# A change to a kernel

A Trainium2 kernel in raw Bass. Each change is traced through the code before it is run; then its result is given, and at the end why.

## The inputs

From the reference program:

~~~python
D_MODEL = 2048
BATCH = 1
SEQ = 512
DEPTH = 1
DEC_BATCH = 8
DEC_SEQ = 4
PAST_LEN = 4096
PAGE_SIZE = 128
HEAD_DIM = 128
N_META = 16
H_ATT = D_MODEL // 256
H_CONV = D_MODEL // 512
H_MLSTM = D_MODEL // 512
D_ATT = H_ATT * HEAD_DIM
D_CONV = H_CONV * HEAD_DIM
D_MLSTM = H_MLSTM * HEAD_DIM
D_MIX = D_ATT + D_CONV + D_MLSTM
CONV_WIDTH = 3
D_FF = 4 * D_MODEL
Q_BLOCK = 128
CHUNK = 128
D_IN = 3 * D_ATT + 3 * D_CONV + 4 * D_MLSTM + 2 * H_MLSTM
ALPHA = (2 * DEPTH) ** 0.25
BETA_INIT = (8 * DEPTH) ** -0.25
SB_SCALE = HEAD_DIM ** -0.5
SB_BIAS_INIT = -6.0
MLSTM_K_SCALE = HEAD_DIM ** -0.5
LN_EPS = 1e-5
RMS_EPS = 1e-6
kernel_name = 'hymba_sb_conv_mlstm_step'
_drawn_inputs = setup_inputs
def setup_inputs(seed: int = 0) -> dict:
    key = jax.random.key(seed)
    ks = jax.random.split(key, 23)
    f32 = jnp.float32
    n_pages = PAST_LEN // PAGE_SIZE
    n_phys = (DEC_BATCH * n_pages * 5) // 4
    def nrm(k, shape, scale=1.0):
        return jax.random.normal(k, shape, f32) * scale
    page_table = jax.random.permutation(ks[4], n_phys)[: DEC_BATCH * n_pages]
    page_table = page_table.reshape(DEC_BATCH, n_pages).astype(jnp.int32)
    return {
        'x_prompt': nrm(ks[0], (BATCH, SEQ, D_MODEL)),
        'x_sample': nrm(ks[1], (DEC_BATCH, DEC_SEQ, D_MODEL)),
        'cache_k': nrm(ks[2], (DEPTH, n_phys, PAGE_SIZE, H_ATT, HEAD_DIM)),
        'cache_v': nrm(ks[3], (DEPTH, n_phys, PAGE_SIZE, H_ATT, HEAD_DIM)),
        'page_table': page_table,
        'state_conv': nrm(ks[5], (DEPTH, DEC_BATCH, CONV_WIDTH - 1, D_CONV)),
        'state_C': nrm(ks[6], (DEPTH, DEC_BATCH, H_MLSTM, HEAD_DIM, HEAD_DIM), 0.1),
        'state_n': nrm(ks[7], (DEPTH, DEC_BATCH, H_MLSTM, HEAD_DIM), 0.1),
        'state_m': nrm(ks[8], (DEPTH, DEC_BATCH, H_MLSTM)),
        'meta_tokens': nrm(ks[9], (N_META, D_MODEL)),
        'w_in': nrm(ks[10], (DEPTH, D_MODEL, D_IN), D_MODEL ** -0.5),
        'sb_bias': SB_BIAS_INIT + nrm(ks[22], (DEPTH, H_ATT), 0.1),
        'conv_w': nrm(ks[11], (DEPTH, CONV_WIDTH, D_CONV), CONV_WIDTH ** -0.5),
        'b_i': nrm(ks[12], (DEPTH, H_MLSTM), 0.1),
        'b_f': 3.0 + nrm(ks[13], (DEPTH, H_MLSTM), 0.5),
        'g_mix': 1.0 + nrm(ks[14], (DEPTH, D_MIX), 0.05),
        'w_out': nrm(ks[15], (DEPTH, D_MIX, D_MODEL), BETA_INIT * D_MIX ** -0.5),
        'ln1_g': 1.0 + nrm(ks[16], (DEPTH, D_MODEL), 0.05),
        'ln1_b': nrm(ks[17], (DEPTH, D_MODEL), 0.02),
        'w_up': nrm(ks[18], (DEPTH, D_MODEL, D_FF), D_MODEL ** -0.5),
        'w_down': nrm(ks[19], (DEPTH, D_FF, D_MODEL), BETA_INIT * D_FF ** -0.5),
        'ln2_g': 1.0 + nrm(ks[20], (DEPTH, D_MODEL), 0.05),
        'ln2_b': nrm(ks[21], (DEPTH, D_MODEL), 0.02),
    }
def setup_inputs(seed=0):
    import zlib
    import numpy as np
    out = dict(_drawn_inputs(seed))
    spreads = {}
    factors = {'ln1_b': 2.687, 'ln2_b': 2.772}
    for name, (base, spread) in spreads.items():
        noise = np.random.default_rng([zlib.crc32(name.encode()), seed]).standard_normal(out[name].shape)
        drawn = base * np.exp(spread * noise) if base else spread * noise
        out[name] = __import__('jax').numpy.asarray(drawn.astype(out[name].dtype))
    for name, factor in factors.items():
        out[name] = (out[name] * factor).astype(out[name].dtype)
    return out
~~~

## The kernel

This version passes the check below. Parts that the changes do not touch are left out, as marked.

~~~python
import math
from contextlib import ExitStack
import concourse.bass as bass
from concourse import mybir
F32 = mybir.dt.float32
F32R = mybir.dt.float32r
I32 = mybir.dt.int32
ALU = mybir.AluOpType
ACT = mybir.ActivationFunctionType
P = 128
D = 2048
KT = D // P
KH = KT // 2
NMETA, SEQ = 16, 512
TP = NMETA + SEQ
NB, NQ = 8, 4
NS = NB * NQ
T = TP + NS
HALF = T // 2
NTT = 5
TAIL = T - 4 * P
TM = T - NMETA
HALF_M = TM // 2
TT = [(t * P, P if t < 4 else TAIL) for t in range(NTT)]
TTM = [(t * P, P if t < 4 else NS) for t in range(NTT)]
HA, HC, HM = 8, 4, 4
HD = 128
NPAGE, PAGE = 32, 128
# ... lines 29 to 35 left out
U_MQ, U_MK, U_MV, U_MO = (3 * HA + 3 * HC + i * HM for i in range(4))
U_GATE = U_MO + HM
COL_GATE = U_GATE * HD
class Chain:
    def __init__(self, eng, sem, base=0):
        self.eng, self.sem, self.base, self.n = eng, sem, base, 0
    def __call__(self, ins):
        self.n += 1
        ins.then_inc(self.sem, 1)
        self.eng.wait_ge(self.sem, self.base + self.n)
# ... lines 46 to 49 left out
def two(ap):
    return ap.rearrange("p (a b) -> p a b", a=2)
def page_of(eng, dram, pages, n):
    return bass.ds(eng.value_load(pages[0:1, bass.ds(n, 1)], min_val=0, max_val=dram["cache_k"].shape[1] - 1), 1)
# ... lines 54 to 58 left out
    return bass.AP(column.tensor, column.offset, [column.ap[0], [0, n]])
NSTEP = 8
NR = PAGE // 32
NJ = HA // 2
ROW = HA * HD
# ... lines 64 to 86 stand in the diff
def value_slot(m):
    return m % VR if m < LAST else (VR, VR + 1, 1, 2, 0)[(m - LAST) % (VR + EXTRA)]
def value_before(m):
    return next((n for n in range(m - 1, -1, -1) if value_slot(n) == value_slot(m)), None)
def value_fill(m):
    return 1 + sum(value_slot(n) == value_slot(m) for n in range(m))
def value_issue(m):
    n = value_before(m)
    return TAIL_SLOT - 2 if m in (LAST, LAST + 1) else (-1 if n is None else n // 2) + LAG
def without_meta(u):
    return u < U_K or U_BC <= u < U_CC or U_MQ <= u < U_MK or U_MO <= u < U_GATE
def half_columns(u, half):
# ... lines 99 to 106 stand in the diff
    keep["prj_sems"] = []
    RAW, WH, STAGE = 3, 3, 3
    XT = 4 * NTT
    with ExitStack() as ctx:
        def sb(name, shape, dt=F32):
            return ctx.enter_context(nc.sbuf_tensor("prj_" + name, shape, dt))
        def sem(name):
            keep["prj_sems"].append(nc.alloc_semaphore("prj_" + name))
            return keep["prj_sems"][-1]
        def ps(name, shape):
            return ctx.enter_context(nc.psum_tensor("prj_" + name, shape, F32))
        xh, xl = sb("xh", [P, KT, T], F32R), sb("xl", [P, KT, T], F32R)
        raw = [sb(f"raw{i}", [P, CK, 2 * P]) for i in range(RAW)]
        wh = [sb(f"wh{i}", [P, CK, 2 * P], F32R) for i in range(WH)]
        wl = [sb(f"wl{i}", [P, CK, 2 * P], F32R) for i in range(WH)]
        stage = [sb(f"stage{i}", [P, T]) for i in range(STAGE)]
# ... lines 123 to 127 left out
        fade, drop, enter = ig, lf, x1[:, 0:NS]
        small = spare[0:HM, 7 * T:7 * T + 96]
        cols = keep["cols"]
        b_col, e_col = (cols[:, i * NTT * HM:(i + 1) * NTT * HM].rearrange("p (t m) -> p t m", t=NTT) for i in range(2))
# ... lines 132 to 139 left out
        aT = base[:, 2 * NR * ROW:2 * NR * ROW + 1024].rearrange("p (s j w c) -> p s j w c", s=NSTEP, j=NJ, w=4)
# ... lines 141 to 143 left out
        page_of_row, lane, key_rows = (sb(x, [P, NB * NSTEP], I32) for x in ("page_of_row", "lane", "key_rows"))
        x_nat = [k_nat[t // 2][:, 2 * (t % 2):2 * (t % 2) + 2, :] for t in range(4)] + [v_nat[:, 0:2, :]]
        x_nat = [x.rearrange("p a n -> p (a n)") for x in x_nat]
        G = ps("G", [P, 4, 512])
        S = ps("S", [P, 2, 512])
        O, X = ps("O", [P, 512]), ps("X", [P, 512])
        BANKS = [G[:, i, :] for i in range(4)] + [S[:, 0, :], S[:, 1, :], O[:, :], X[:, :]]
        x_in = [sem(f"x_in{i}") for i in range(NTT)]
        raw_full = [sem(f"raw_full{i}") for i in range(RAW)]
        stored = [sem(f"stored{i}") for i in range(STAGE)]
        k_in = [sem(f"k_in{i}") for i in range(2)]
        v_in = [sem(f"v_in{i}") for i in range(VR)]
        (x_ps, xh_done, xl_done, scratch_out, hi_done, lo_done, unit0_done, chunk_done, evac_done, consts, small_in, pages_in,
         table_in, kt_done, q_done, qk_done, p_done, dve, a_done, aT_ps, aT_done, av_done, o_copied, oT_ps,
         o_taken, gate_in, gate_dve, gate_act, gate_ps, gate_out, att_in) = (sem(x) for x in (
             "x_ps xh_done xl_done scratch_out hi_done lo_done unit0_done chunk_done evac_done consts small_in pages_in "
             "table_in kt_done q_done qk_done p_done dve a_done aT_ps aT_done av_done o_copied oT_ps "
             "o_taken gate_in gate_dve gate_act gate_ps gate_out att_in").split())
        v_in += [sem(f"v_last{i}") for i in range(EXTRA)]
# ... lines 163 to 174 stand in the diff
                eng.wait_ge(lo_done, n - RAW + 1)
            if gate_chunk(n):
                k0 = 8 * (n - QCHUNK)
                src = w_in[:, k0:k0 + 8, COL_GATE + 8 - P:COL_GATE + 8]
# ... lines 179 to 185 stand in the diff
        def _(sp):
            meta, xp = dram["meta_tokens"], dram["x_prompt"][0]
            xs = dram["x_sample"].rearrange("b q d -> (b q) d")
            load_w(sp, 0)
            for t, (t0, r) in enumerate(TT):
                if t == 0:
                    sp.dma_start(x_nat[0][0:NMETA, :], meta).then_inc(x_in[0], 16)
                    sp.dma_start(x_nat[0][NMETA:P, :], xp[0:P - NMETA, :]).then_inc(x_in[0], 16)
                elif t < 4:
                    sp.dma_start(x_nat[t], xp[t0 - NMETA:t0 - NMETA + P, :]).then_inc(x_in[t], 16)
                else:
                    sp.dma_start(x_nat[4][0:NMETA, :], xp[SEQ - NMETA:SEQ, :]).then_inc(x_in[4], 16)
                    sp.dma_start(x_nat[4][NMETA:TAIL, :], xs).then_inc(x_in[4], 16)
            def load_v(m):
                if value_before(m) is not None:
                    sp.wait_ge(av_done, value_before(m) + 1)
                elif m >= LAST:
                    sp.wait_ge(kt_done, NB * NSTEP - 1)
                step, half = divmod(m, 2)
                b, s = divmod(step, NSTEP)
                for q in range(2):
                    src = dram["cache_v"][0][page_of(sp, dram, pages, b * NPAGE + 8 * (2 * half + q) + s)].rearrange("a t h d -> (a t) (h d)")
                    sp.dma_start(value(m, q), src).then_inc(v_in[value_slot(m)], 16)
            def load_gates():
                sp.wait_ge(qk_done, NB * NSTEP)
                is_stored(sp, U_GATE)
                gates = dram["prj_scratch"][U_GATE]
# ... lines 213 to 218 left out
            def load_heads():
                sp.wait_ge(kt_done, NB * NSTEP)
                sp.dma_start(bias8, every_partition(dram["sb_bias"], HA)).then_inc(att_in, 16)
                for h in range(2):
                    for j, u in enumerate((U_Q, U_K, U_V)):
                        is_stored(sp, u + h)
                        sp.dma_start(keep["heads"][h][j], dram["prj_scratch"][u + h]).then_inc(att_in, 16)
            for n in range(1, RAW):
                load_w(sp, n)
            sp.dma_start(pages[:, :], dram["page_table"].rearrange("(a b) n -> a (b n)", a=1)).then_inc(pages_in, 16)
# ... lines 229 to 235 stand in the diff
                if k == -QCHUNK:
                    sp.wait_ge(pages_in, 16)
# ... lines 238 to 245 stand in the diff
                    if value_issue(m) == k:
                        load_v(m)
                if k == TAIL_SLOT + 2:
                    load_heads()
# ... lines 250 to 253 left out
                sp.dma_start(dram["m_sample"][0].rearrange("b m -> m b"), small[:, 80:80 + NB]).then_inc(gate_out, 16)
            sp.wait_ge(gate_act, 3)
            sp.dma_start(dram["gate_scratch"][:, T:T + NS], enter).then_inc(gate_out, 16)
            sp.wait_ge(gate_out, 64)
# ... lines 258 to 264 stand in the diff
            G_.memset(ident[:, :], 0.0).then_inc(consts, 1)
            po.wait_ge(consts, 1)
            G_.affine_select(out=ident[:, :], in_=ident[:, :], compare_op=ALU.not_equal, fill=1.0, base=0,
                             pattern=[[-1, P]], channel_multiplier=1).then_inc(consts, 1)
# ... lines 269 to 274 left out
            for quarter in range(4):
                ins = G_.iota(lane[32 * quarter:32 * (quarter + 1), :], pattern=[[0, NB * NSTEP]], base=0, channel_multiplier=1)
# ... lines 277 to 283 left out
            with nc.allow_non_contiguous_dma("128 words"):
                bias = dram["sb_bias"]
                for j in range(NJ):
                    for w in range(4):
                        for g in range(2):
                            row = 32 * j + 8 * w + NQ * g
# ... lines 290 to 292 left out
            for n in range(NB * NSTEP):
                if n < 2:
                    po.wait_ge(chunk_done, 4 + 5 * n)
# ... lines 296 to 300 left out
            po.wait_ge(kt_done, NB * NSTEP)
# ... lines 302 to 312 left out
            G_.memset(mask_tail[0:NMETA, 512:TP], 1.0).then_inc(consts, 1)
# ... lines 314 to 316 left out
            G_.affine_select(out=mask_tail[:, 0:512], in_=mask_tail[:, 0:512], compare_op=ALU.is_ge, fill=0.0,
                             base=NMETA - 1, pattern=[[0, 512]], channel_multiplier=-1)
# ... lines 319 to 321 left out
        def _(pe):
            mm, tr = nc.tensor.matmul, nc.tensor.transpose
            pe.wait_ge(consts, 2)
            for t, (t0, r) in enumerate(TT):
                pe.wait_ge(x_in[t], 32 if t in (0, 4) else 16)
                for g in range(4):
# ... lines 328 to 330 left out
                        pe.wait_ge(xl_done, n - 7)
                    for k in range(4):
                        last = tr(BANKS[n % 8][:, k * r:(k + 1) * r], x_nat[t][0:r, (4 * g + k) * P:(4 * g + k + 1) * P],
                                  ident[0:r, 0:r])
# ... lines 335 to 365 stand in the diff
            def scores(k):
                b, s = divmod(k, NSTEP)
                pe.wait_ge(kt_done, k + 1)
                if s == 0:
# ... lines 370 to 378 left out
            def weigh(k):
                b, s = divmod(k, NSTEP)
# ... lines 381 to 383 left out
                for half in range(2):
                    m = 2 * k + half
                    pe.wait_ge(v_in[value_slot(m)], 32 * value_fill(m))
                    for q in range(2):
                        quarter = 2 * half + q
                        for j in range(NJ):
                            last = mm(O[32 * j:32 * j + 2 * NQ, 0:2 * HD], aT[:, s, j, quarter, :],
                                      value(m, q)[:, 2 * HD * j:2 * HD * (j + 1)],
                                      start=(s == 0 and quarter == 0), stop=(s == NSTEP - 1 and quarter == 3))
                    last.then_inc(av_done, 1)
            def turn(b, half):
                pe.wait_ge(a_done, b + 1)
                if b + half > 0:
                    pe.wait_ge(aT_done, 2 * b + half)
                if b > 1 and half == 0:
                    pe.wait_ge(o_taken, b - 1)
                for s in range(4):
                    last = tr(X[:, s * P:(s + 1) * P], prob[:, (4 * half + s) * P:(4 * half + s + 1) * P], ident[:, :])
                last.then_inc(aT_ps, 1)
# ... lines 403 to 408 left out
            def turn_gates():
                pe.wait_ge(p_done, 2 * NB)
                pe.wait_ge(gate_dve, 2)
                pe.wait_ge(gate_act, 3)
                for n, row in enumerate((gap, drop)):
                    for t, (t0, r) in enumerate(TT):
                        tr(S[0:r, 0, 64 * n + HM * t:64 * n + HM * (t + 1)], row[:, t0:t0 + r], ident[0:HM, 0:HM])
# ... lines 416 to 431 stand in the diff
                    turn_gates()
            turn_output(NB - 1)
        @block.scalar
        def _(ac):
            A = nc.scalar.activation
            def high(n):
                ac.wait_ge(raw_full[n % RAW], 16 * (n // RAW + 1))
                if n >= WH:
                    ac.wait_ge(chunk_done, n - WH + 1)
# ... lines 441 to 443 left out
            for x in stage:
                A(x[:, 0:NMETA], ident[:, 0:NMETA], ACT.Copy, scale=0.0)
            for n in range(XT):
                t, g = divmod(n, 4)
                t0, r = TT[t]
# ... lines 449 to 476 stand in the diff
                    ac.wait_ge(evac_done, HA)
                else:
                    ac.wait_ge(qk_done, NSTEP * b)
                for quarter in range(4):
                    for db in range(4):
                        out = qd[32 * quarter:32 * (quarter + 1), :, 0, db, 8 * quarter:8 * quarter + NQ]
                        row, j = out.ap[0], out.ap[1]
                        out = bass.AP(out.tensor, out.offset, [row, j, [4 * 32 + NQ, 2], [1, NQ]])
                        ins = A(out, qs[32 * db:32 * (db + 1), :, NQ * b:NQ * (b + 1)].rearrange("p (j g) q -> p j g q", g=2), ACT.Copy)
                ins.then_inc(q_done, 1)
            def probabilities(b, half):
                ac.wait_ge(qk_done, NSTEP * b + 4 * half + 4)
                if b == 0 and half == 0:
                    ac.wait_ge(small_in, 16 * 8 * NJ)
                if b > 0 and half == 0:
                    ac.wait_ge(aT_ps, 2 * b)
                A(prob[:, 512 * half:512 * (half + 1)].rearrange("p (s i r) -> p s r i", s=4, r=NR),
                  S[:, half, :].rearrange("p (s r i) -> p s r i", s=4, r=NR), ACT.Sigmoid, bias=brow[:, 0:1], scale=SCALE).then_inc(p_done, 1)
            def weights(b, half):
                ac.wait_ge(aT_ps, 2 * b + half + 1)
                if b > 0 and half == 0:
                    ac.wait_ge(av_done, 2 * NSTEP * b)
                A(aT[:, 4 * half:4 * half + 4, :, :, :].rearrange("p s j w c -> p (s j w c)"), X[:, :], ACT.Copy).then_inc(aT_done, 1)
            def output(b):
                ac.wait_ge(av_done, 2 * NSTEP * (b + 1))
                if b > 0:
                    ac.wait_ge(oT_ps, b)
                A(o_sb[:, :], O[:, 0:2 * HD], ACT.Copy).then_inc(o_copied, 1)
            loaded = RAW
            for k in range(-QCHUNK, NSLOT):
                b, s = divmod(k, NSTEP)
                late, turning = divmod(k - LAG, NSTEP)
                if s == 0 and 1 <= b <= NB:
# ... lines 510 to 532 stand in the diff
                if k == TAIL_SLOT + 3:
                    ac.wait_ge(gate_dve, 1)
                    A(lf, cf, ACT.Exp).then_inc(gate_act, 1)
                    ac.wait_ge(gate_act, 1)
                    A(x1, lf, ACT.Ln, bias=1.0).then_inc(gate_act, 1)
                if k == TAIL_SLOT + 4:
                    ac.wait_ge(gate_dve, 2)
                    A(drop, m_run, ACT.Exp, scale=-1.0)
                    A(enter, f[:, 0:NS], ACT.Exp)
                    A(small[:, 64:64 + NB], f[:, NQ - 1:NS:NQ], ACT.Exp).then_inc(gate_act, 1)
            output(NB - 1)
        @block.vector
        def _(dv):
# ... lines 546 to 555 left out
            for n in range(XT):
                t, g = divmod(n, 4)
# ... lines 558 to 569 left out
            def kept(b, half):
                dv.wait_ge(p_done, 2 * b + half + 1)
# ... lines 572 to 583 left out
            def take_output(b):
                dv.wait_ge(oT_ps, b + 1)
                for g in range(2):
                    src = X[:, g * HD:(g + 1) * HD].rearrange("p (j c) -> p j c", j=NJ)[:, :, NQ * g:NQ * (g + 1)]
# ... lines 588 to 625 left out
            for k in range(-QCHUNK, NSLOT):
                b, s = divmod(k, NSTEP)
                late, turning = divmod(k - LAG, NSTEP)
# ... lines 629 to 645 left out
def phase_mix(nc, dram, keep, rest):
# ... lines 647 to 649 left out
    with ExitStack() as ctx:
        def sb(name, shape, dt=F32):
            return ctx.enter_context(nc.sbuf_tensor("mix_" + name, shape, dt))
        def sem(name):
            return ctx.enter_context(nc.semaphore("mix_" + name))
        def ps(name, shape):
            return ctx.enter_context(nc.psum_tensor("mix_" + name, shape, F32))
# ... lines 657 to 671 left out
        cols = sb("cols", [P, 2 * NTT * HM + HM + HA])
# ... lines 673 to 690 left out
        first = [sum(wide[0:k]) for k in range(NTT)]
# ... lines 692 to 707 left out
        G = [ps(f"G{i}", [P, 2, 512]) for i in range(2)]
        B4, B5, B6, B7 = (ps(f"B{i}", [P, 512]) for i in range(4, 8))
        S45 = [B4, B5]
        AT = [G[0][:, i, :] for i in range(2)]
# ... lines 712 to 730 left out
        SPREAD = (G[1][:, 0, :], G[1][:, 1, :], B5, B6)
# ... lines 732 to 740 left out
        def _(sp):
# ... lines 742 to 771 left out
            for m in range(HM):
                sp.dma_start(m_row[:, m, :], every_partition(rows[m, 0:T], T)).then_inc(rows_in, 16)
                sp.dma_start(sbc[:, m, :], every_partition(rows[m, T:T + NS], NS)).then_inc(rows_in, 16)
            for u in range(2):
                sp.dma_start(w_raw[:, u, :, :], dram["w_out"][0][:, u * P:(u + 1) * P].rearrange("(k p) n -> p k n", p=P))\
                    .then_inc(w_in, 16)
# ... lines 778 to 783 left out
            sp.wait_ge(w_in, 32)
        @block.tensor
        def _(pe):
# ... lines 787 to 818 left out
            def turn(i):
                h, n = divmod(i, NTT)
                t = ORDER[n]
                r = TT[t][1]
                pe.wait_ge(a_done, i + 1)
                if i >= 2:
                    pe.wait_ge(aT_done, i - 1)
                if n == 0:
                    pe.wait_ge(kv_act, h + 1)
                    mm(B6[:, 320:320 + NS], along_row(tn[0:TAIL, h:h + 1], P), ident[0:TAIL, NMETA:TAIL], start=True, stop=True)
                for k in range(t + 1):
                    kr = TT[k][1]
                    last = tr(AT[i % 2][0:kr, k * r:(k + 1) * r], attn[i % 3][0:r, k * P:k * P + kr], ident[0:r, 0:r])
                last.then_inc(aT_ps, 1)
# ... lines 833 to 872 left out
            def similar(m, k):
                q_T, k_T, v_T, o_T = mls[m % 2]
                k0, kr = TT[k]
# ... lines 876 to 878 left out
                end = T if k == 4 else TP
# ... lines 880 to 885 left out
            def gather(m):
# ... lines 887 to 890 left out
                for t, (t0, r) in enumerate(TT):
                    if t < 4:
                        for k in range(t + 1):
                            k0 = TT[k][0]
                            mm(N[t], ws[k][:, t0 - k0:t0 - k0 + P], v[:, k, :], start=(k == 0), stop=(k == t))
                    else:
                        mm(N[4][0:TAIL, :], ws[4][0:TAIL, :], v[0:TAIL, 4, :], start=True, stop=False)
                        for k in range(4):
                            k0 = TT[k][0]
# ... lines 900 to 971 left out
            for h in range(KT):
                if h >= len(SPREAD):
                    pe.wait_ge(norm_done, h - len(SPREAD) + 1)
                out, row = SPREAD[h % len(SPREAD)][:, 0:HALF_M], root_row(h)
                mm(out, along_row(ident_r[:, row:row + 1], P), rs_hi[:, :], start=True, stop=False)
                mm(out, along_row(ident_r[:, row:row + 1], P), rs_lo[:, :], start=False, stop=True).then_inc(bc_ps, 1)
# ... lines 978 to 980 left out
        def _(ac):
            A = nc.scalar.activation
            step = Chain(ac, act)
            def sigmoid(i):
# ... lines 985 to 999 left out
                else:
                    bank = S45[(t + 1) % 2]
# ... lines 1002 to 1005 left out
            def copy_aT(i):
# ... lines 1007 to 1009 left out
                bank = AT[i % 2]
                ac.wait_ge(aT_ps, i + 1)
                if t == 4:
# ... lines 1013 to 1015 left out
                    A(attnT4[0:r, 4, :], bank[0:r, 4 * r:5 * r], ACT.Copy).then_inc(aT_done, 1)
# ... lines 1017 to 1043 left out
            def square(h):
                if h >= len(sq):
                    ac.wait_ge(sq_ps, 1)
                A(sq[h % len(sq)], hT[:, h, NMETA:T], ACT.Square).then_inc(sq_done, 1)
# ... lines 1048 to 1053 left out
            for m in range(HM):
# ... lines 1055 to 1070 left out
                if m == 2:
                    ac.wait_ge(w_in, 32)
# ... lines 1073 to 1096 left out
                for b in range(NB):
                    col = NMETA + NQ * b + NQ - 1
# ... lines 1099 to 1118 left out
            for c in range(2):
                A(sd[c], G[1][:, c, 0:HALF_M], ACT.Sqrt, scale=1.0 / HD, bias=eps[:, 0:1]).then_inc(sd_done, 1)
# ... lines 1121 to 1125 left out
        def _(dv):
            V = nc.vector
            step = Chain(dv, dve)
            step(V.tensor_copy(cols[:, :], keep["cols"]))
# ... lines 1130 to 1153 left out
            for i in range(ITEMS + 4):
# ... lines 1155 to 1161 left out
                if n == 3 and h < HA:
# ... lines 1163 to 1165 left out
                    V.tensor_tensor(hT[:, h, TP:T], own[:, :], B6[:, 256 + NMETA:256 + TAIL], ALU.add).then_inc(tail_done, 1)
# ... lines 1167 to 1187 left out
            def arguments(m, places):
                for n in places:
                    k = ML_ORDER[n]
                    k0, kr = TT[k]
                    end = T if k == 4 else TP
                    V.tensor_scalar(w[m % 2][k][0:kr, :], m_row[0:kr, m, k0:end], b_col[0:kr, k, m:m + 1], 0.0, ALU.add, ALU.min)\
                        .then_inc(e_arg, 1)
            def weights(m, n):
                k = ML_ORDER[n]
                k0, kr = TT[k]
                wk, out = w[m % 2][k], ws[k]
                dv.wait_ge(e_done, NTT * m + n + 1)
                if k == 4:
                    step(V.tensor_tensor(wk[0:kr, :], wk[0:kr, :], mask_tail_le[:, :], ALU.mult))
                else:
                    step(V.tensor_tensor(wk[:, 0:P], wk[:, 0:P], mask_le[:, :], ALU.mult))
                dv.wait_ge(sml_ps, 4 * m + max(n, 1))
                if k == 0:
                    V.tensor_tensor(out[:, 0:512], wk[:, 0:512], SCORE[0], ALU.mult)
                    ins = V.tensor_tensor(out[:, 512:TP], wk[:, 512:TP], B5[:, 0:NMETA], ALU.mult)
                else:
                    ins = V.tensor_tensor(out[0:kr, :], wk[0:kr, :], SCORE[k][0:kr, :], ALU.mult)
                ins.then_inc(w_done, 1)
# ... lines 1211 to 1288 left out
        def _(po):
# ... lines 1290 to 1314 left out
            for h in range(HA):
                po.wait_ge(kv_act, h + 1)
                for n, name in ((1, "k"), (0, "v")):
                    prompt, sample = dram[name + "_prompt"][0, 0], dram[name + "_sample"][0]
                    src = kvn[h % 2]
                    po.dma_start(prompt[0:512, h, :].rearrange("(t p) d -> p t d", p=P), src[:, n, 0:4, :]).then_inc(kv_out[h % 2], 16)
                    po.dma_start(prompt[512:TP, h, :], src[0:NMETA, n, 4, :]).then_inc(kv_out[h % 2], 16)
                    po.dma_start(sample[:, :, h, :].rearrange("b q d -> (b q) d"), src[NMETA:TAIL, n, 4, :]).then_inc(kv_out[h % 2], 16)
# ... lines 1323 to 1345 left out
NPASS = 2 * KT
# ... lines 1347 to 1352 left out
def phase_out(nc, dram, keep, big):
# ... lines 1354 to 1356 left out
    with ExitStack() as ctx:
# ... lines 1358 to 1370 left out
        def sem(name):
            return ctx.enter_context(nc.semaphore("out_" + name))
# ... lines 1373 to 1381 left out
        G = big["G"]
        R, SQ = G[3], G[2]
        SPREAD = [x[:, i, 0:HALF_M] for x in (R, SQ) for i in range(2)]
# ... lines 1385 to 1395 left out
        def _(sp):
            w_out = dram["w_out"][0].rearrange("(k p) n -> p k n", p=P)
            w_up = dram["w_up"][0].rearrange("(k p) n -> p k n", p=P)
            def load_w(n):
                src, u = (w_out, n % KT) if n < NPASS else (w_up, n - NPASS)
                for i, ks in enumerate(HALF_K):
                    sp.wait_ge(lo_done, 2 * (n - 2) + i + 1)
                    sp.dma_start(raw[n % 2][:, ks, :], src[:, ks, u * P:(u + 1) * P]).then_inc(raw_full[n % 2], 16)
            def load_x(j):
# ... lines 1405 to 1407 left out
                at = NMETA + c * HALF_M
# ... lines 1409 to 1439 left out
        def _(pe):
# ... lines 1441 to 1455 left out
            def spread(h):
                if h >= len(SPREAD):
                    pe.wait_ge(norm_done, h - len(SPREAD) + 1)
                row = along_row(ident_r[:, root_row(h):root_row(h) + 1], P)
                mm(SPREAD[h % len(SPREAD)], row, root_hi[:, :], start=True, stop=False)
                mm(SPREAD[h % len(SPREAD)], row, root_lo[:, :], start=False, stop=True).then_inc(bc_ps, 1)
# ... lines 1462 to 1697 left out
CH = 6
NBLK = DFF // (2 * P)
NUP = NBLK - 2
NCHK = NUP // CH
NPAIR = KT // 2
def phase_ff(nc, dram, keep, big):
    xh, xl, raw, ring_h, ring_l, y, G = (big[x] for x in ("xh", "xl", "raw", "ring_h", "ring_l", "y", "G"))
# ... lines 1705 to 1717 left out
    with ExitStack() as ctx:
        def sem(name):
            return ctx.enter_context(nc.semaphore("ff_" + name))
        u2 = keep["small"][:, 0:FB * TM].rearrange("p (a n) -> p a n", a=FB)
        HI, LO = xh + big["th"], xl + big["tl"]
# ... lines 1723 to 1727 left out
        def over(name, shape, at, dt=F32):
# ... lines 1729 to 1735 left out
        SUMS = ("T1", "T3", "T2", "T4")
        COMBOS = 7
# ... lines 1738 to 1755 left out
        X = [[G[2 * i + d // 2][:, d % 2, :] for d in range(DOWN)] for i in range(2)]
# ... lines 1757 to 1779 left out
        def part(slot, kp):
# ... lines 1781 to 1803 left out
        def weights_in(g, role):
            if g < NUP:
                return raw_full[role], 16 * (g + 2)
            place, times = five_at(g, role)
# ... lines 1808 to 1814 left out
        def block_u(b, k, c):
            at = 4 + 2 * (1 - k) + c
# ... lines 1817 to 1821 left out
        def sum_of(b, name):
            at = SUMS.index(name)
# ... lines 1824 to 1832 left out
        def _(sp):
# ... lines 1834 to 1842 left out
            def load_role(g, role):
# ... lines 1844 to 1847 left out
                k0, cols = 1 + CH * chunk, slice((2 * p + role // 2) * P, (2 * p + role // 2 + 1) * P)
                landed, to = five_full[five_at(g, role)[0]], weights_of(g, role)
                if in_halves(g, role):
                    for i in range(2):
                        sp.dma_start(to[:, :, P * i:P * (i + 1)], w_pairs[:, role % 2, k0 + i:k0 + CH:2, cols]).then_inc(landed, 16)
                else:
                    sp.dma_start(to.rearrange("p a (b n) -> p (a b) n", n=P), w_pairs[:, role % 2, k0:k0 + CH, cols]).then_inc(landed, 16)
# ... lines 1855 to 1861 left out
            def fill_window(chunk, n, j):
                at = 2 * COMBOS * chunk + 2 * n + j
# ... lines 1864 to 1967 left out
            for d in range(DOWN):
                sp.dma_start(ys[:, QUARTERS[d]], out_s[NS * d:NS * (d + 1), :]).then_inc(stored, 16)
            for t in range(NT - 1):
                sp.wait_ge(end_dve, DVE_AT[f"out {t}"])
                sp.dma_start(yp[tokens(t), :], out[t]).then_inc(stored, 16)
            for d in range(DOWN):
                sp.wait_ge(end_dve, DVE_AT[f"out 3.{d}"])
                sp.dma_start(yp[tokens(3), QUARTERS[d]], out[3][:, QUARTERS[d]]).then_inc(stored, 16)
            for q in range(4):
                sp.wait_ge(raw_full[q], 16 * NBLK)
            sp.wait_ge(stored, 16 * (DOWN + NT - 1 + DOWN))
        @block.tensor
        def _(pe):
# ... lines 1981 to 2012 left out
            def seven(g):
                banks, wide = banks_of(g), g < NUP
                v = g - NUP
                for n, (role, x) in enumerate(PRODUCTS):
# ... lines 2017 to 2031 left out
                    if wide:
                        hi, lo, nk = HI[x], LO[x], KH
                    else:
# ... lines 2035 to 2037 left out
                        at = 2 * COMBOS * chunk + 2 * n
                        hi, lo = (window[:, (at + j) % NSLOTS, :, :] for j in range(2))
                        nk = CH
# ... lines 2041 to 2060 left out
            def down_last(base):
# ... lines 2062 to 2064 left out
                for t in range(NT):
                    if t >= 2:
                        pe.wait_ge(end_dve, DVE_AT[f"centre {t - 2}"])
                    for d in range(DOWN):
# ... lines 2069 to 2073 left out
                        bank = X[t % 2][d]
# ... lines 2075 to 2095 left out
        def _(ac):
            A = nc.scalar.activation
            def high(n, src, wide=True):
# ... lines 2099 to 2104 left out
                A(ring(ring_h, n, wide), src, ACT.Copy).then_inc(hi_done, 1)
            def take(m, out):
                A(two(out), G[m][:, :, 0:HALF_M], ACT.Copy).then_inc(copied, 1)
# ... lines 2108 to 2140 left out
            def copy(out, bank, g, n):
                ac.wait_ge(up_done, product_at(g, n))
                A(out, bank, ACT.Copy).then_inc(copied, 1)
# ... lines 2144 to 2165 left out
            for g in range(NUP):
                b, banks = block_of(g), banks_of(g)
# ... lines 2168 to 2217 left out
        def _(dv):
            V = nc.vector
            def low(n, src, wide=True):
                dv.wait_ge(hi_done, n + 1)
                V.tensor_tensor(ring(ring_l, n, wide), src, ring(ring_h, n, wide).bitcast(F32), ALU.subtract).then_inc(lo_done, 1)
            def relu_square(x):
                V.scalar_tensor_tensor(x, x, 0.0, x, ALU.max, ALU.mult).then_inc(relu_done, 1)
            def add_first(t):
                dv.wait_ge(down_ps, t + 1)
                out = two(y[:, first_tile(t), :])
                V.scalar_tensor_tensor(out, G[2 + t % 2][:, :, 0:HALF_M], 1.0 / ALPHA, out, ALU.mult, ALU.add).then_inc(y_done, 1)
# ... lines 2229 to 2316 left out
            for g in range(NUP):
                b, banks = block_of(g), banks_of(g)
# ... lines 2319 to 2340 left out
            def to_y(out, src):
                V.scalar_tensor_tensor(out, src, 1.0 / ALPHA, out, ALU.mult, ALU.add).then_inc(y_done, 1)
# ... lines 2343 to 2347 left out
            for v in range(NVISIT):
                g = NUP + v
                p, banks = v % NPAIR, banks_of(g)
# ... lines 2351 to 2444 left out
            for d, cols in enumerate(QUARTERS):
                if d == 3:
                    root(3)
                V.scalar_tensor_tensor(out[3][:, cols], X[1][d], mv[:, 4:5], gain[:, cols], ALU.subtract, ALU.mult).then_inc(end_dve, 1)
# ... lines 2449 to 2475 left out
def phase_mlp(nc, dram, keep):
    with ExitStack() as ctx:
# ... lines 2478 to 2485 left out
            tiles = [nc.alloc_sbuf_tensor_at(f"big_x{n}{i}", [P, KH, HALF_M], F32R, offset=big["at"] + (at + j) * COMBO)[:, :, :]
                     for i, at in enumerate(COMBO_AT)]
            big["x" + n], big["t" + n] = tiles[0:4], tiles[4:7]
        big["G"] = [ctx.enter_context(nc.psum_tensor(f"big_G{i}", [P, 2, 512], F32)) for i in range(4)]
# ... lines 2490 to 2499 left out
def program(nc, dram):
    with ExitStack() as ctx:
        def sb(name, shape, dt=F32):
            return ctx.enter_context(nc.sbuf_tensor(name, shape, dt))
# ... lines 2504 to 2528 left out
def kernel(**inputs):
# ... lines 2530 to 2533 left out
    arrays, dram = {}, {}
# ... lines 2535 to 2537 left out
        dram[name] = nc.dram_tensor("in_" + name, a.shape, mybir.dt.from_np(a.dtype), kind="ExternalInput").ap()
    for name, shape in _OUTS:
        dram[name] = nc.dram_tensor("out_" + name, shape, F32, kind="ExternalOutput").ap()
    dram["x_scratch"] = nc.dram_tensor("x_scratch", (2, P, KT, T), F32, kind="Internal").ap()
    dram["prj_scratch"] = nc.dram_tensor("prj_scratch", (NUNIT, P, T), F32, kind="Internal").ap()
# ... lines 2543 to 2548 left out
~~~

## The check

Each version is built for the chip and then run in the instruction-level simulator with its race detector on. The run must end, and the outputs must be finite and agree with the reference within bounds. A version can fail by a data race, a semaphore race, a deadlock, NaN or inf, wrong values, a read of memory that it has not written, or a refusal by the build. The simulator fills memory that was never written with NaN and refuses most reads of bytes that still belong to an earlier tile. The race detector takes semaphore waits and drains, with what follows from them, as order. Queue order serves between TensorE's matmuls and transposes, except in the row-tile case below; on another engine it does not order a compute instruction's write after an earlier compute instruction's read, whatever the distance. It also counts as data races, when nothing orders them, two engines on one PSUM bank and 32-partition quadrant, reads included; two matmuls from different row tiles of one tiling mode into one bank and quadrant; and two Pool instructions in which different Q7 cores both read or both write the same 16 partitions, the cores being counted from each operand's start partition. A wait on an engine's compute instruction covers its earlier compute instructions. Most reads of SBUF or PSUM bytes last written under another tensor's name are refused, padding included.

## Change 1, to the kernel above

~~~diff
--- before.py
+++ after.py
@@ -64,23 +64,29 @@
 NUNIT = 53
 GATE_ROW = 120
 CK = 4
-NCHUNK = 4 * (NUNIT // 2) + 2
-QCHUNK = 4 * (HA // 2)
+NQPAIR = HA // 2
+QCHUNK = 4 * NQPAIR
+NWHOLE = 4 * (NUNIT // 2) + 2
+NCHUNK = NWHOLE + QCHUNK
+GATE_AT = HA
+NPLACE = NUNIT + HA
 LAG = NSTEP + 1
 NSLOT = NB * NSTEP + LAG
-LIGHT = 4
+LIGHT = 8
 TAIL_SLOT = NB * NSTEP
 def first_chunk(k):
     if k <= LAG:
         return QCHUNK + k
-    if k <= NB * NSTEP + 1:
-        return QCHUNK + LAG + (NCHUNK - QCHUNK - LAG - LIGHT) * (k - LAG) // (NB * NSTEP + 1 - LAG)
-    return NCHUNK - LIGHT + LIGHT * (k - NB * NSTEP - 1) // (LAG - 1)
+    if k <= TAIL_SLOT + 1:
+        whole = 2 * (NWHOLE - QCHUNK - LAG)
+        work = (whole + QCHUNK - LIGHT) * (k - LAG) // (TAIL_SLOT + 1 - LAG)
+        return QCHUNK + LAG + work // 2 if work <= whole else NWHOLE + work - whole
+    return NCHUNK - LIGHT + LIGHT * (k - TAIL_SLOT - 1) // (LAG - 1)
 def chunks_of(k):
     return range(max(0, first_chunk(k)), min(NCHUNK, first_chunk(k + 1)))
 def pair_and_part(n):
     return divmod(n if n < QCHUNK else n - 2, 4)
-SPILL_AT = 7
+SPILL_EVERY = 6
 NLOAD = 2 * NB * NSTEP
 LAST = NLOAD - 2 * NSTEP
 VR, EXTRA = 3, 2
@@ -99,8 +105,23 @@
     if without_meta(u):
         return slice(NMETA + half * HALF_M, NMETA + (half + 1) * HALF_M)
     return slice(half * HALF, (half + 1) * HALF)
-def place(u):
-    return HA if u == U_GATE else u if u < HA else u + 1
+def pair_units(p):
+    return 2 * (p - NUNIT // 2 if p >= NUNIT // 2 else p)
+def pair_halves(p):
+    return (1,) if p < NQPAIR else (0, 1) if p < NUNIT // 2 else (0,)
+def pair_banks(p, j):
+    if p < NQPAIR:
+        return (2 * j + 1 - p % 2,)
+    return (2 * j, 2 * j + 1) if p < NUNIT // 2 else (2 * j + p % 2,)
+def place(p, j):
+    return 2 * p + j + (1 if p >= NQPAIR else 0)
+def pair_of_place(n):
+    return divmod(n if n < GATE_AT else n - 1, 2)
+def places_of(u):
+    if u == U_GATE:
+        return (GATE_AT,)
+    p, j = divmod(u, 2)
+    return (place(p, j), place(p + NUNIT // 2, j)) if u < HA else (place(p, j),)
 def phase_project(nc, dram, keep):
     ident, qs, o_dec = (keep[x] for x in ("ident", "qs", "o_dec"))
     base = keep["base"]
@@ -163,12 +184,14 @@
         block = ctx.enter_context(nc.Block())
         def gate_chunk(n):
             return QCHUNK <= n < QCHUNK + 2
-        def unit_chunks(u):
-            return QCHUNK + 2 if u == U_GATE else 4 * (u // 2) + 4 + (2 if u >= HA else 0)
+        def chunks_until(n):
+            p, j = pair_of_place(n)
+            return QCHUNK + 2 if n == GATE_AT else 4 * p + 4 + (2 if p >= NQPAIR else 0)
         def ending(k):
-            return [u for u in range(NUNIT) if unit_chunks(u) - 1 in chunks_of(k)]
+            return [n for n in range(NPLACE) if chunks_until(n) - 1 in chunks_of(k)]
         def is_stored(eng, u):
-            eng.wait_ge(stored[place(u) % STAGE], 16 * (place(u) // STAGE + 1))
+            for n in places_of(u):
+                eng.wait_ge(stored[n % STAGE], 16 * (n // STAGE + 1))
         w_in = dram["w_in"][0].rearrange("(k p) n -> p k n", p=P)
         def load_w(eng, n):
             if n >= RAW:
@@ -179,7 +202,8 @@
                 out = flat(raw[n % RAW][:, :, :]).rearrange("p (k n) -> p k n", k=8)
             else:
                 p, part = pair_and_part(n)
-                src = w_in[:, CK * part:CK * part + CK, 2 * P * p:2 * P * (p + 1)]
+                col = P * pair_units(p)
+                src = w_in[:, CK * part:CK * part + CK, col:col + 2 * P]
                 out = raw[n % RAW][:, :, :]
             eng.dma_start(out, src).then_inc(raw_full[n % RAW], 16)
         @block.sync
@@ -229,7 +253,7 @@
             def spill_x(n):
                 half, g = divmod(n, 4)
                 sp.wait_ge(xl_done, XT)
-                sp.wait_ge(chunk_done, SPILL_AT + n)
+                sp.wait_ge(chunk_done, first_chunk(LAG + SPILL_EVERY * n))
                 sp.dma_start(dram["x_scratch"][half][:, 4 * g:4 * g + 4, :], (xl if half else xh)[:, 4 * g:4 * g + 4, :].bitcast(F32))\
                     .then_inc(scratch_out, 16)
             for k in range(-QCHUNK, NSLOT):
@@ -238,8 +262,8 @@
                     sp.wait_ge(x_ps, XT)
                     for m in range(VR):
                         load_v(m)
-                if 0 <= k + QCHUNK < 8:
-                    spill_x(k + QCHUNK)
+                if k >= LAG and (k - LAG) % SPILL_EVERY == 0 and (k - LAG) // SPILL_EVERY < 8:
+                    spill_x((k - LAG) // SPILL_EVERY)
                 if k == TAIL_SLOT:
                     load_gates()
                 for m in range(VR, NLOAD):
@@ -258,7 +282,7 @@
             sp.wait_ge(att_in, 112)
             sp.wait_ge(scratch_out, 16 * 8)
             for i in range(STAGE):
-                sp.wait_ge(stored[i], 16 * len(range(i, NUNIT, STAGE)))
+                sp.wait_ge(stored[i], 16 * len(range(i, NPLACE, STAGE)))
         @block.gpsimd
         def _(po):
             G_ = nc.gpsimd
@@ -335,31 +359,41 @@
                     last.then_inc(x_ps, 1)
             pe.wait_ge(xh_done, XT)
             pe.wait_ge(xl_done, XT)
-            def product_of(n, u, j, nk, width, k0, first, end):
+            def product_of(n, u, j, halves, banks, nk, width, k0, first, end):
                 w_hi = flat(wh[n % WH][:, :, :]).rearrange("p (k n) -> p k n", k=nk)
                 w_lo = flat(wl[n % WH][:, :, :]).rearrange("p (k n) -> p k n", k=nk)
                 m = slice(j * P, (j + 1) * P) if width == 2 * P else slice(0, P)
-                for half in range(2):
+                for half, bank in zip(halves, banks):
                     cols = half_columns(u, half)
-                    out = G[:, 2 * j + half, 0:cols.stop - cols.start]
+                    out = G[:, bank, 0:cols.stop - cols.start]
                     for k in range(nk):
                         mm(out, w_hi[:, k, m], xh[:, k0 + k, cols], start=(first and k == 0), stop=False)
                         mm(out, w_hi[:, k, m], xl[:, k0 + k, cols], start=False, stop=False)
                         last = mm(out, w_lo[:, k, m], xh[:, k0 + k, cols], start=False, stop=(end and k == nk - 1))
                 return last
+            def bank_free(p, j):
+                if p == NQPAIR:
+                    pe.wait_ge(evac_done, GATE_AT + 1)
+                elif p >= 2 and (p < NQPAIR or p >= NUNIT // 2 + 2):
+                    pe.wait_ge(evac_done, place(p - 2, j) + 1)
+                elif p == NUNIT // 2 + 1:
+                    pe.wait_ge(evac_done, place(p - 2, j) + 1)
+                elif p > NQPAIR:
+                    pe.wait_ge(evac_done, place(p - 1, j) + 1)
             def chunk(n):
                 pe.wait_ge(lo_done, n + 1)
                 if gate_chunk(n):
                     g = n - QCHUNK
                     if g == 0:
-                        pe.wait_ge(evac_done, HA - 1)
-                    product_of(n, U_GATE, 0, 8, P, 8 * g, g == 0, g == 1).then_inc(chunk_done, 1)
+                        pe.wait_ge(evac_done, place(NQPAIR - 1, 0) + 1)
+                    product_of(n, U_GATE, 0, (0, 1), (0, 1), 8, P, 8 * g, g == 0, g == 1).then_inc(chunk_done, 1)
                 else:
                     p, part = pair_and_part(n)
                     for j in range(2):
-                        if part == 0 and p > 0:
-                            pe.wait_ge(evac_done, place(U_GATE) + 1 if 2 * p == HA else place(2 * (p - 1) + j) + 1)
-                        last = product_of(n, 2 * p + j, j, CK, 2 * P, CK * part, part == 0, part == 3)
+                        if part == 0:
+                            bank_free(p, j)
+                        last = product_of(n, pair_units(p) + j, j, pair_halves(p), pair_banks(p, j), CK, 2 * P, CK * part,
+                                          part == 0, part == 3)
                         if part == 3 and j == 0:
                             last.then_inc(unit0_done, 1)
                     last.then_inc(chunk_done, 1)
@@ -416,16 +450,20 @@
                 tr(S[0:NB, 0, 32:32 + HM], small[:, 64:64 + NB], ident[0:HM, 0:HM]).then_inc(gate_ps, 1)
             for k in range(-QCHUNK, NSLOT):
                 b, s = divmod(k - LAG, NSTEP)
-                if b >= 0 and s == 0:
+                if b > 0 and s == 0:
                     turn(b, 0)
                 for n in chunks_of(k):
                     chunk(n)
-                if b >= 0 and s == 0:
+                if b == 0 and s == 0:
+                    turn(b, 0)
+                if b > 0 and s == 0:
                     turn(b, 1)
                 if b > 0 and s == 1:
                     turn_output(b - 1)
                 if 0 <= k < NB * NSTEP:
                     scores(k)
+                if b == 0 and s == 0:
+                    turn(b, 1)
                 if b >= 0:
                     weigh(k - LAG)
                 if k == TAIL_SLOT + 5:
@@ -449,28 +487,37 @@
                 ac.wait_ge(x_ps, n + 1)
                 A(xh[:, 4 * g:4 * g + 4, t0:t0 + r], BANKS[n % 8][:, 0:4 * r].rearrange("p (k r) -> p k r", k=4),
                   ACT.Copy).then_inc(xh_done, 1)
-            def evac(u):
-                if u % 2 == 0 and u != U_GATE:
-                    ac.wait_ge(unit0_done, u // 2 + 1)
+            def evac(n):
+                p, j = pair_of_place(n)
+                if n == GATE_AT or j == 1:
+                    ac.wait_ge(chunk_done, chunks_until(n))
                 else:
-                    ac.wait_ge(chunk_done, unit_chunks(u))
-                at = half_columns(u, 0).start
-                banks = G[:, 2 * (u % 2):2 * (u % 2) + 2, 0:(T - at) // 2]
-                if u < HA:
-                    A(qs[:, u, :], G[:, 2 * (u % 2) + 1, HALF_M - NS:HALF_M], ACT.Copy)
-                n = place(u)
+                    ac.wait_ge(unit0_done, p + 1)
                 if n >= STAGE:
                     ac.wait_ge(stored[n % STAGE], 16 * (n // STAGE))
-                out = two(stage[n % STAGE][:, at:T])
+                row = stage[n % STAGE]
+                u = U_GATE if n == GATE_AT else pair_units(p) + j
+                if u >= HA:
+                    at = half_columns(u, 0).start
+                    first = 0 if n == GATE_AT else 2 * j
+                    out, banks = two(row[:, at:T]), G[:, first:first + 2, 0:(T - at) // 2]
+                else:
+                    half, bank = pair_halves(p)[0], pair_banks(p, j)[0]
+                    out, banks = row[:, half_columns(u, half)], G[:, bank, 0:HALF_M]
+                    if half == 1:
+                        A(qs[:, u, :], G[:, bank, HALF_M - NS:HALF_M], ACT.Copy)
                 if U_MO <= u < U_GATE:
                     ins = A(out, banks, ACT.Sigmoid)
                 else:
                     ins = A(out, banks, ACT.Copy, scale=(SCALE if U_MK <= u < U_MV else 1.0))
                 ins.then_inc(evac_done, 1)
-            def store(u):
-                n = place(u)
+            def store(n):
+                p, j = pair_of_place(n)
+                u = U_GATE if n == GATE_AT else pair_units(p) + j
+                half = pair_halves(p)
+                cols = slice(0, T) if n == GATE_AT or len(half) == 2 else slice(NMETA + HALF_M, T) if half == (1,) else slice(0, NMETA + HALF_M)
                 ac.wait_ge(evac_done, n + 1)
-                ac.dma_start(dram["prj_scratch"][u], stage[n % STAGE][:, :]).then_inc(stored[n % STAGE], 16)
+                ac.dma_start(dram["prj_scratch"][u][:, cols], stage[n % STAGE][:, cols]).then_inc(stored[n % STAGE], 16)
             def queries(b):
                 if b == 0:
                     ac.wait_ge(xl_done, XT)
@@ -510,23 +557,25 @@
                     probabilities(b - 1, 1)
                 if s == 0 and 0 <= b < NB:
                     queries(b)
-                if late >= 0 and turning == 0:
-                    if late > 0:
-                        output(late - 1)
+                if late > 0 and turning == 0:
+                    output(late - 1)
                     weights(late, 0)
                 if s == 4 and 0 <= b < NB:
                     probabilities(b, 0)
                 ahead = list(chunks_of(k + 1))
                 for n in ahead[0:1]:
                     high(n)
-                if late >= 0 and turning == 0:
+                for n in ending(k):
+                    evac(n)
+                if late > 0 and turning == 0:
                     weights(late, 1)
-                for u in ending(k):
-                    evac(u)
                 for n in ahead[1:]:
                     high(n)
-                for u in ending(k):
-                    store(u)
+                for n in ending(k):
+                    store(n)
+                if late == 0 and turning == 0:
+                    for half in range(2):
+                        weights(0, half)
                 while loaded < min(NCHUNK, first_chunk(k + 2) + RAW):
                     load_w(ac, loaded)
                     loaded += 1
~~~

### Trace

1. The diff, in order.
 - Constants: NQPAIR, NWHOLE, longer NCHUNK, GATE_AT, NPLACE, LIGHT=8; `first_chunk` gets a half-cost tail; SPILL_EVERY replaces SPILL_AT.
 - `place` is replaced by pair helpers: `pair_units`, `pair_halves`, `pair_banks`, `place(p, j)`, `places_of`.
 - `chunks_until`, `ending` and `is_stored` work on places, with the `stored` semaphores.
 - `load_w` picks its `w_in` column from `pair_units`.
 - `spill_x` moves to slots 9, 15, ..., with a new `chunk_done` threshold.
 - The final `stored` waits cover NPLACE.
 - TensorE: `product_of` takes halves and banks; `bank_free` waits on `evac_done`; the `turn(0, *)` order changes.
 - ScalarE: `evac` and `store` work by place, stores cover part of the columns, and evac/`weights` are reordered.

2. Numbers. NQPAIR=4, QCHUNK=16, NWHOLE=4*26+2=106, NCHUNK=122, NPLACE=61, LAG=9, NSLOT=73. Chunk 121 gives (121-2)/4: pair 29, part 3. Pairs 26..29 revisit units 0..7. `place(29, 1)`=58+1+1=60, the last place. `pair_of_place(9)`=(4,0), and 60 gives (29,1). The numbering is consistent.

3. Is every column of a query unit written? With T=560, HALF_M=272, half 1 is 288..560 and half 0 is 16..288. The first visit stores 288..560; the second stores 0..288. `qs` comes from bank columns 240..272, which are tokens 528..560, the samples. Columns 0..15 of the second store hold what an earlier unit left in `stage`: initialised and finite, no longer zero. Units such as U_MQ already leave such columns with an older unit's values. How the mix phase uses query meta columns is partly in omitted lines; the visible `square` starts at NMETA. No fault shows.

4. Do banks collide? Pairs 0..3 use banks (1,3), (0,2), (1,3), (0,2). Pair 2 waits for `place(0, j)+1`. The gate uses banks 0 and 1 and waits evac_done 7, covering place 6 (bank 0) and place 4 (bank 1). Pair 4 waits 9, past the gate and place 7. Pair 26 (0,2) and pair 27 (1,3) both wait on pair 25's places; pair 28 waits on pair 26 and pair 29 on pair 27. Each bank's previous reader is covered.

5. Can the staging ring race or lock? `evac(n)` waits `16 * (n // STAGE)` on place n-3. A slot ends at most one pair, so n-3 was stored in an earlier slot. `is_stored` for query unit 0 waits for places 0 and 53; place 53 belongs to pair 26, whose last chunk is 109, before slot 66 where `load_heads` runs. That closes it.

6. Does the new order at slot 9 lock? `first_chunk(9)`=25, so TensorE runs chunk 25, `turn(0, 0)`, `scores(9)`, `turn(0, 1)`. ScalarE runs high(26), evac of places 11 and 12 (chunk_done 26, met by chunk 25), high(27), the stores, then `weights(0, 0)` and `weights(0, 1)`. `turn(0, 1)` waits aT_done 1, given by `weights(0, 0)`, which needs only `turn(0, 0)`. For b>0, `weights(late, 0)` still precedes the highs. No cycle appears in the printed lines.

7. Can spills block value loads? The spill at slot k waits for the chunks before slot k. TensorE's `weigh` at slot step+9 uses value 2*step+1, issued at slot (2*step-2)//2+9 = step+8, an earlier slot. The wait can be met from earlier slots. The last spill is at slot 51.

8. How many chunks does a slot take? For 9<k<=65, work = 170*(k-9)//56 and whole=162.
 - k=10: 3, so chunk 26. k=11: 6, so 28.
 - k=37: 85, so 67; k=36: 81, so 65. Two chunks.
 - k=62: 9010//56=160, so 105.
 - k=63: 9180//56=163, above 162, so 107.
 - k=64: 9350//56=166, so 110.
 - k=65: 170, so 114. k=66: 115, and k=73: 122.
 Slot 63 takes 107..109. Slot 64 takes 110..113, four chunks.

9. Is the raw-weight prefetch far enough ahead for four? After the SP loads of chunks 0..2, all later loads come from ScalarE at the end of each slot: `while loaded < min(NCHUNK, first_chunk(k + 2) + RAW)`. At the end of slot 62 the bound is `first_chunk(64) + 3` = 113, so the last load issued is chunk 112. In slot 63, `ahead = list(chunks_of(k + 1))` is [110, 111, 112, 113]. ScalarE issues high(110), evac of places 53 and 54 (pair 26 ends at chunk 109), then high(111), high(112), high(113).

10. high(113) starts with `ac.wait_ge(raw_full[n % RAW], 16 * (n // RAW + 1))`: raw_full[2] >= 16*38 = 608. Loads on slot 2 so far are chunks 2, 5, ..., 110, 37 of them, reaching 592. Does another engine issue load 113? SP's calls are `load_w(sp, 0)` and `range(1, RAW)` only; its slot loop issues spills, values, gates and heads. The load of 113 stands in the `while` at the end of ScalarE's own slot 63, behind this wait. The wait can never be met.

11. Do earlier slots suffer the same? For slot 63's three chunks, slot 61 ends with bound `first_chunk(63) + 3` = 110, so 109 is loaded before slot 62 runs high(107..109). A slot of up to RAW=3 chunks works; four is one too many. The `chunk_done` >= 111 wait in high(113) would be satisfiable, since chunk 110 depends only on high(110) and its low part; the raw load alone is missing. In the former schedule, 77 chunks over 56 slots gave at most two per slot.

12. Weighing. Banks, places, columns and spills close on printed waits. ScalarE stops at high(113) on every schedule, waiting for a DMA that only its own later instruction would issue. TensorE then lacks chunk 113 and everything behind it. The forecast is a deadlock, well before outputs can be compared.

Verdict before the run: it deadlocks (chance of passing: 3 in 100).

### Result

The version deadlocked.

~~~text
DeadlockException: Deadlock detected!
simulate(): machine quiescent with 52 timeline(s) still parked — deadlock:
  core 0 I-12606: parked on SemWait { wait: SyncWait { sync_type: semaphore, id: 121, ant_name: Some("prj_lo_done"), wait_mode: sem_ge_imm, wait_value: Some(114), wait_reg: None }, receive_overhead_ns: 29 }
  core 0 I-
~~~

## Trying a fix

Step 10 found it: the cut message's parked wait, `prj_lo_done` at 114, is for chunk 113, whose `high(113)` lacks its load. No slot may take over `RAW` = 3 chunks. `LIGHT = 10` makes `work` exactly 3*(k-9).

~~~diff
--- before.py
+++ after.py
@@ -73,5 +73,5 @@
 LAG = NSTEP + 1
 NSLOT = NB * NSTEP + LAG
-LIGHT = 8
+LIGHT = 10
 TAIL_SLOT = NB * NSTEP
 def first_chunk(k):
~~~

Slots 63, 64 and 65 now begin at chunks 106, 109 and 112, and slot 73 still gives 122. The last eight slots take one or two chunks each. Slot 62 ends with chunk 111 loaded, all that slot 63's `high` calls need. Places 53 and 54 are stored in slot 64, before `load_heads`. The remaining risk is a fault in the unprinted VectorE order or in the new half-unit stores, which the early stop would have hidden. Chance of passing: 86 in 100.

The patched version passed the check.

The pass confirms that three chunks in slot 64 close the deadlock, and it bears out the half-unit stores, banks and spill order. The patched version was not run on a chip. The patch cures the fault and drops nothing of the change but its tail count: the last eight slots take ten chunks instead of eight. Loading a missing chunk before its `high`, with its `lo_done` wait met, is another place to mend; no run tried it.

## Why change 1 failed

The rule comes from the code: a slot may take at most `RAW` chunks, because ScalarE issues the next slot's `high` calls before the loads in its own `while`. The same `while` stands in the passing kernel, where the schedule of at most two chunks per slot protects it. A chip would hang too, since the unmet wait precedes its only producer on ScalarE's in-order stream.

The trace in hindsight. The forecast was right, and its cause is the real one. Steps 8 to 10 decided it.

Step 7 is false where it says value 2*step+1 is "issued at slot (2*step-2)//2+9 = step+8". Value 1 (step 0) is issued with the first `VR` values at slot `-QCHUNK`. In the tail, m = 113 (step 56) is issued at `TAIL_SLOT - 2` = 62, which is step+6. Value 117 (step 58) follows 112 and is issued at 65, which is step+7. All three are still before `weigh`, so its conclusion stands.

Step 6 is false where it gives places 11 and 12 one wait. Place 11 has j = 0, so its `evac` waits for `unit0_done` at 6, and only place 12 waits for `chunk_done` at 26. Chunk 25 meets both waits.

Step 11 says too much where it has chunk 110 depend "only on high(110) and its low part". Chunk 110 is part 0 of pair 27, so `bank_free(27, j)` also waits for the evacuations of places 51 and 52. ScalarE issues those in slot 62, before `high(113)`, so the `chunk_done` wait can still be met.

Step 3's reading of the query meta columns rested partly on left-out lines. The patched version keeps those stores, as well as the banks and spill code, so its pass settles them for this check.

To carry over. When a change redistributes work over slots, compute the largest number of chunks in any slot, the joins of the schedule included, and compare it with the prefetch depth if the same engine issues the loads after consuming them.
